# A change to a kernel

A Trainium2 kernel in Tile for eight cores. Each change is traced through the code before it is run; then its result is given, and at the end why.

## The inputs

From the reference program:

~~~python
D_MODEL = 2048
BATCH = 1
SEQ = 256
DEPTH = 1
MEM_LEN = 256
D_ATTN = D_MODEL // 2
D_POOL = D_MODEL - D_ATTN
DIFF_HEAD_DIM = 128
N_DIFF_HEADS = D_ATTN // (2 * DIFF_HEAD_DIM)
D_IN = 3 * D_ATTN + D_POOL
POOL_WINDOWS = (2, 4, 8, 16)
N_POOL_GROUPS = len(POOL_WINDOWS)
POOL_GROUP_DIM = D_POOL // N_POOL_GROUPS
N_XATTN_HEADS = 4
XATTN_HEAD_DIM = D_MODEL // N_XATTN_HEADS
D_FF = -(-8 * D_MODEL // (3 * 256)) * 256
Q_BLOCK = 128
EPS = 1e-6
NEG_INF = -1e30
kernel_name = "hymba_diffattn_pool_hybrid"
_drawn_inputs = setup_float32
def setup_float32(seed: int = 0) -> dict:
    key = jax.random.key(0)
    ks = jax.random.split(key, 24)
    def nrm(k, shape, s):
        return jax.random.normal(k, shape, jnp.float32) * s
    def gain(k, shape):
        return 1.0 + 0.02 * jax.random.normal(k, shape, jnp.float32)
    return {
        "x": nrm(ks[0], (BATCH, SEQ, D_MODEL), 1.0),
        "mem": nrm(ks[1], (BATCH, MEM_LEN, D_MODEL), 1.0),
        "norm_mix": gain(ks[2], (DEPTH, D_MODEL)),
        "w_in": nrm(ks[3], (DEPTH, D_MODEL, D_IN), D_MODEL ** -0.5),
        "lambda_q1": nrm(ks[4], (DEPTH, DIFF_HEAD_DIM), 0.1),
        "lambda_k1": nrm(ks[5], (DEPTH, DIFF_HEAD_DIM), 0.1),
        "lambda_q2": nrm(ks[6], (DEPTH, DIFF_HEAD_DIM), 0.1),
        "lambda_k2": nrm(ks[7], (DEPTH, DIFF_HEAD_DIM), 0.1),
        "subln": gain(ks[8], (DEPTH, 2 * DIFF_HEAD_DIM)),
        "pool_w": nrm(ks[9], (DEPTH, N_POOL_GROUPS, POOL_GROUP_DIM, POOL_GROUP_DIM), POOL_GROUP_DIM ** -0.5),
        "pool_scale": gain(ks[10], (DEPTH, D_POOL)),
        "w_o": nrm(ks[11], (DEPTH, D_MODEL, D_MODEL), D_MODEL ** -0.5),
        "norm_xattn": gain(ks[12], (DEPTH, D_MODEL)),
        "norm_mem": gain(ks[13], (DEPTH, D_MODEL)),
        "wq_x": nrm(ks[14], (DEPTH, D_MODEL, D_MODEL), D_MODEL ** -0.5),
        "wkv_x": nrm(ks[15], (DEPTH, D_MODEL, 2 * D_MODEL), D_MODEL ** -0.5),
        "wo_x": nrm(ks[16], (DEPTH, D_MODEL, D_MODEL), D_MODEL ** -0.5),
        "norm_ffn": gain(ks[17], (DEPTH, D_MODEL)),
        "w_gate": nrm(ks[18], (DEPTH, D_MODEL, D_FF), D_MODEL ** -0.5),
        "w_up": nrm(ks[19], (DEPTH, D_MODEL, D_FF), D_MODEL ** -0.5),
        "w_down": nrm(ks[20], (DEPTH, D_FF, D_MODEL), D_FF ** -0.5),
        "norm_final": gain(ks[21], (D_MODEL,)),
    }
def setup_float32(seed=0):
    import zlib
    import numpy as np
    out = dict(_drawn_inputs(seed))
    spreads = {}
    factors = {'norm_mix': 2.795,
     'lambda_q1': 7.738,
     'subln': 6.254,
     'pool_scale': 5.693,
     'norm_xattn': 8.0,
     'norm_mem': 8.0,
     'norm_ffn': 4.758,
     'norm_final': 2.764}
    for name, (base, spread) in spreads.items():
        noise = np.random.default_rng([zlib.crc32(name.encode()), seed]).standard_normal(out[name].shape)
        drawn = base * np.exp(spread * noise) if base else spread * noise
        out[name] = __import__('jax').numpy.asarray(drawn.astype(out[name].dtype))
    for name, factor in factors.items():
        out[name] = (out[name] * factor).astype(out[name].dtype)
    return out
def setup_inputs():
    return {k: jnp.asarray(v).astype(jnp.bfloat16) for k, v in setup_float32(0).items()}
~~~

## The kernel

This version passes the check below.

~~~python
import math
import numpy as np
import ml_dtypes
from concourse import mybir
import concourse.bass as bass
from concourse.libnrt import logical_to_physical_core_id
GROUP = [list(range(8))]
EPS = 1e-6
ALL = ("core_a", "core_b", "hbm")
AF = mybir.ActivationFunctionType
OP = mybir.AluOpType
AX = mybir.AxisListType
ET = mybir.EngineType
def input_shard_spec():
    return {
        "x": (None, None, ALL),
        "mem": (None, None, ALL),
        "norm_mix": (None, ALL),
        "norm_mem": (None, ALL),
        "norm_xattn": (None, ALL),
        "norm_ffn": (None, ALL),
        "norm_final": (ALL,),
        "wq_x": (None, None, ALL),
        "w_o": (None, None, ALL),
        "wo_x": (None, None, ALL),
        "w_gate": (None, None, ALL),
        "w_up": (None, None, ALL),
        "w_down": (None, None, ALL),
    }
def _consts():
    out = np.zeros((8, 128, 258), np.float32)
    outh = np.zeros((8, 128, 256), np.float32)
    a = np.arange(128)
    for r in range(8):
        h, j = r // 2, r % 2
        wl = (2, 4, 8, 16)[h]
        own = j * 128 + a
        for i in range(2):
            keys = i * 128 + a
            m = np.where(keys[None, :] <= own[:, None], 0.0, -1e30)
            out[r, :, i * 128:(i + 1) * 128] = m
            t = own[None, :]
            s = keys[:, None]
            cnt = np.minimum(t + 1, wl)
            A = np.where((s <= t) & (s > t - wl), 1.0 / cnt, 0.0) - (s == t)
            outh[r, :, i * 128:(i + 1) * 128] = A
        out[r, :, 256] = 1.0 - j
        out[r, :, 257] = j
    return out.astype(ml_dtypes.bfloat16), outh.astype(np.float16)
def kernel(tc, ins, outs):
    nc = tc.nc
    bf = mybir.dt.bfloat16
    f32 = mybir.dt.float32
    hf = mybir.dt.float16
    out = outs[0]
    KB = 1024
    cb, ch = _consts()
    cdram = nc.inline_tensor(cb, name="percore_consts")
    hdram = nc.inline_tensor(ch, name="percore_consts_h")
    pid = nc.partition_id()
    j = pid % 2
    jo = 1 - j
    h = pid // 2
    with tc.sbuf_pool(name="sb", bufs=1) as sb, tc.psum_pool(name="ps", bufs=4) as pp:
        cur = [108 * KB]
        def at(off, shape, dt, name):
            return sb.tile(shape, dt, name=name, tag=name, offset=off)
        def new(shape, dt, name):
            n = 4 if dt == f32 else 2
            for s in shape[1:]:
                n *= s
            n = (n + 31) // 32 * 32
            t = at(cur[0], shape, dt, name)
            cur[0] += n
            assert cur[0] <= 200 * KB, (name, cur[0])
            return t
        def bank(dt=f32, tag="bk"):
            return pp.tile([128, 512 if dt == f32 else 1024], dt, name="bank", tag=tag)
        def acc():
            return bank(f32, "acc")
        xs = at(0, [128, 2, 256], bf, "xs")
        ms = at(1 * KB, [128, 2, 256], bf, "ms")
        XTt = [at(8 * KB, [128, 8, 128], hf, "XT00"), at(10 * KB, [128, 8, 128], hf, "XT01"), at(12 * KB, [128, 8, 256], hf, "XT1")]
        XT = [[XTt[0][:], XTt[1][:]], [XTt[2][:, :, 0:128], XTt[2][:, :, 128:256]]]
        MT = [at((24 + 4 * z) * KB, [128, 8, 256], hf, f"MT{z}") for z in range(2)]
        wi = at(32 * KB, [128, 2, 2, 8, 256], bf, "wi")
        wk = at(48 * KB, [128, 2, 8, 256], bf, "wk")
        wv = at(56 * KB, [128, 2, 8, 256], bf, "wv")
        wo = at(76 * KB, [128, 16, 256], bf, "wo")
        wq = at(84 * KB, [128, 16, 256], bf, "wq")
        wox = at(92 * KB, [128, 16, 256], bf, "wox")
        Exs = new([128, 8, 4], bf, "Exs")
        Ems = new([128, 8, 4], bf, "Ems")
        E1p = new([128, 8, 256], hf, "E1p")
        E1a = new([128, 8, 256], hf, "E1a")
        E2a = new([128, 8, 256], hf, "E2a")
        E2b = new([128, 8, 256], hf, "E2b")
        E2s = new([128, 8, 4], bf, "E2s")
        E3 = [new([128, 8, 256], bf, f"E3{c}") for c in range(2)]
        E4a = new([128, 8, 256], bf, "E4a")
        E4b = new([128, 8, 256], bf, "E4b")
        E4s = new([128, 8, 4], bf, "E4s")
        E5 = [new([128, 8, 256], bf, f"E5{i}") for i in range(5)] + [new([64, 8, 256], bf, "E55")]
        E6 = [new([128, 8, w], bf, f"E6{c}") for c, w in enumerate((258, 130, 130))]
        ORA = new([128, 2, 512], hf, "ORA")
        ORB = new([128, 2, 512], hf, "ORB")
        Kr = new([128, 2, 256], hf, "Kr")
        PTr = new([128, 2, 128], hf, "PTr")
        qR = new([128, 2, 128], hf, "qR")
        cst = new([128, 258], bf, "cst")
        idt = new([128, 128], bf, "idt")
        csth = new([128, 256], hf, "csth")
        idh = new([128, 128], hf, "idh")
        mask = cst[:, 0:256]
        ident = idt[:]
        Apool = csth[:, 0:128], csth[:, 128:256]
        identh = idh[:]
        grow = new([8, 128], bf, "grow")
        gmx = new([128, 4], bf, "gmx")
        gT = new([128, 48], f32, "gT")
        gF = new([128, 256], bf, "gF")
        lamr = new([1, 4, 128], bf, "lamr")
        pw = new([128, 2, 256], bf, "pw")
        ones = new([128, 128], f32, "ones")
        onesb = new([128, 128], bf, "onesb")
        o2048 = new([128, 1], bf, "o2048")
        small = new([128, 96], f32, "small")
        sqa = new([128, 256], bf, "sqa")
        sqd = new([128, 256], bf, "sqd")
        diag = new([128, 2, 128], f32, "diag")
        rsB = new([128, 256], f32, "rsB")
        rsBm = new([128, 256], f32, "rsBm")
        x1 = new([128, 2, 256], f32, "x1")
        sq2 = new([128, 2, 256], bf, "sq2")
        sc = [0]
        def col(n=1):
            c = small[:, sc[0]:sc[0] + n]
            sc[0] += n
            return c
        SYNC = mybir.DependencyInfo(mybir.DependencyClass.Sync, mybir.DependencyReason.DATA)
        V, A, G, PE = nc.vector, nc.scalar, nc.gpsimd, nc.tensor
        recv = [*XTt, *MT, Exs, Ems, E1p, E1a, E2a, E2b, E2s, *E3, E4a, E4b, E4s, *E5, *E6, Kr, qR, PTr]
        x, mem = ins["x"], ins["mem"]
        wz = new([128, 256], bf, "wz")
        V.memset(wz[:], 0.0)
        V.memset(onesb[:], 1.0)
        G.affine_select(idt[:], onesb[:], [[1, 128]], OP.is_equal, 0.0, base=0, channel_multiplier=-1)
        with tc.collective(replica_groups=GROUP, shared_outs=[t[:] for t in recv] + [ORA[:, 1, :], ORB[:, 1, :]], sems=32) as cc, \
                tc.manual_schedule():
            S = list(cc.sems)
            si = [0]
            def bcast(dst, src, pat="R p f -> S p R f"):
                s = S[si[0]]
                si[0] += 1
                inc = cc.remote_dma_broadcast_einops(dst, src, remote_sem=s, repeat=pat)
                return lambda: cc.wait_inc(s, inc, acquire=[dst])
            def pairx(parts):
                ws = []
                for _ in parts:
                    ws.append(S[si[0]])
                    si[0] += 1
                for arm in tc.SwitchCoreId([ET.Pool], n=128):
                    ph = logical_to_physical_core_id(arm.logical ^ 1, arm.node_id_4)
                    for s, (dst, src) in zip(ws, parts):
                        cc.remote_dma(dst, src, remote_sem=s, pid=ph % 8, routing_id=arm.pa.rid, dma_engine_mask=0xffff)
                return [lambda s=s, dst=dst: cc.wait_inc(s, 16, acquire=[dst]) for s, (dst, src) in zip(ws, parts)]
            def ld(out_, in_, after=None, eng=nc.sync):
                i = eng.dma_start(out=out_, in_=in_)
                if after is not None:
                    tc.add_manual_dep(getattr(i, "ins", i), getattr(after, "ins", after).name, SYNC, reason="pace")
                return i
            ld2 = lambda o, i: ld(o, i, eng=nc.scalar)
            own = bass.ds(pid * 256, 256)
            ld(xs[:], x[0].rearrange("(t p) f -> p t f", p=128))
            ld2(gmx[:, 0:2], ins["norm_mix"][0].rearrange("(c p) -> p c", p=128))
            A.preload_act_table_set("natural_log_exp_and_others")
            ld2(gmx[:, 2:4], ins["norm_mem"][0].rearrange("(c p) -> p c", p=128))
            wiv = ins["w_in"][0].rearrange("(r z p) (s c) -> p r z s c", z=2, p=128, s=2)
            def ld_wi(z, s, q, after=None):
                ld(wi[:, z, s, 4 * q:4 * q + 4, :], wiv[:, 4 * q:4 * q + 4, z, s, bass.ds(j * 1024 + h * 256, 256)], after=after)
            ld_wi(0, 0, 0)
            ld_wi(0, 0, 1)
            wkvv = ins["wkv_x"][0].rearrange("(r z p) (s c) -> p r z s c", z=2, p=128, s=2)
            def ld_kv(s, z, q, after=None):
                ld((wk, wv)[s][:, z, 4 * q:4 * q + 4, :], wkvv[:, 4 * q:4 * q + 4, z, s, own], after=after)
            def warm(n):
                b = bank()
                for _ in range(n):
                    PE.matmul(b[:, 0:256], wz[:, 0:128], wz[:], start=True, stop=True)
            warm(4)
            V.memset(ones[:], 1.0)
            V.tensor_copy(idh[:], idt[:])
            V.memset(o2048[:], 1.0 / 2048.0)
            epsc, epsd, l08 = col(1), col(1), col(1)
            V.memset(epsc, EPS)
            V.memset(epsd, EPS / 256.0)
            V.memset(l08, math.log(0.8))
            f0 = col(2)
            def rsqrt(o_, i_, by16=False, bias=0.0):
                A.activation(o_, i_, AF.Ln, bias=epsd if by16 else epsc, scale=1.0 / 256.0 if by16 else 1.0)
                return A.activation(o_, o_, AF.Exp, scale=-0.5, bias=bias)
            def part_sq(src):
                p = col(2)
                A.activation(sqa[:], src[:, 0, :], AF.Square, scale=2048.0 ** -0.5, accum_out=p[:, 0:1])
                V.scalar_tensor_tensor(sqd[:], src[:, 1, :], 1.0 / 2048.0, src[:, 1, :], OP.mult, OP.mult, accum_out=p[:, 1:2])
                return p
            def send_sq(p, Es, hl):
                V.tensor_copy(hl[:, 0:2], p)
                V.tensor_tensor(hl[:, 2:4], p, hl[:, 0:2], OP.subtract)
                return bcast(Es[:], hl[:])
            def rstd(E, by16):
                ss, rs = col(2), col(2)
                V.reduce_sum(ss, E[:].rearrange("p r (l t) -> p t l r", l=2), AX.XY)
                rsqrt(rs, ss, by16)
                return rs
            def rowb(rs, c=1.0, out_=None):
                for t in range(2):
                    V.tensor_scalar(diag[:, t, :], ident, rs[:, t:t + 1], None, OP.mult)
                b = bank()
                for t in range(2):
                    PE.matmul(b[:, t * 128:(t + 1) * 128], ones[:], diag[:, t, :], start=True, stop=True)
                A.activation((out_ or rsB)[:], b[:, 0:256], AF.Copy, scale=c)
            def xpose(src, z):
                b = bank(bf)
                for t in range(2):
                    PE.transpose(b[:, t * 128:(t + 1) * 128], src[:, t, z * 128:(z + 1) * 128], ident)
                return b
            xsT = new([128, 2, 2, 128], hf, "xsT")
            hlx = new([128, 4], bf, "hlx")
            hlm = new([128, 4], bf, "hlm")
            msT = new([128, 2, 256], hf, "msT")
            V.tensor_scalar(gT[:, 0:2], gmx[:, 0:2], 1.0 / 16.0, None, OP.mult)
            wx = []
            px_ = part_sq(xs)
            for z in range(2):
                b = xpose(xs, z)
                V.tensor_scalar(xsT[:, z, 0, :], b[:, 0:128], gT[:, z:z + 1], None, OP.mult)
                gi = A.activation(xsT[:, z, 1, :], b[:, 128:256], AF.Copy, scale=gT[:, z:z + 1])
                if z == 0:
                    for t in range(2):
                        wx.append(bcast(XTt[t][:], xsT[:, 0, t, :]))
                else:
                    wx.append(bcast(XTt[2][:], xsT[:, 1, :, :].rearrange("p t f -> p (t f)")))
            wx.append(send_sq(px_, Exs, hlx))
            ld_wi(1, 0, 0, after=gi)
            ld_wi(1, 0, 1)
            ld(ms[:], mem[0].rearrange("(t p) f -> p t f", p=128))
            for z in range(2):
                for q in range(2):
                    ld_wi(z, 1, q)
            ld2(cst[:], cdram[bass.ds(pid, 1), :, :].rearrange("a p f -> p (a f)"))
            for i, n in enumerate(("lambda_q1", "lambda_k1", "lambda_q2", "lambda_k2")):
                ld(lamr[:, i, :], ins[n][0:1, :], eng=G)
            for n, r in (("subln", 4), ("norm_xattn", 0), ("norm_ffn", 2)):
                ld(grow[r:r + 2, :], ins[n][0].rearrange("(a b) -> a b", b=128), eng=G)
            ld(grow[6:8, :], ins["pool_scale"][0, bass.ds(h * 256, 256)].rearrange("(a b) -> a b", b=128), eng=G)
            warm(6)
            bqk = [acc(), acc()]
            bvu = [acc(), acc()]
            def sp2(ap):
                return ap.rearrange("p (t f) -> p t f", f=128)
            def mm_qk(z, r0, r1, ts, ms_=(0, 1)):
                for t in ts:
                    for m in ms_:
                        for r in range(r0, r1):
                            PE.matmul(bqk[m][:, t * 128:(t + 1) * 128], wi[:, z, 0, r, m * 128:(m + 1) * 128], XT[z][t][:, r, :],
                                      start=z == 0 and r == 0 and t == 0, stop=z == 1 and r == 7 and t == 1)
            def mm_vu(z, r0, r1):
                for t in range(2):
                    for r in range(r0, r1):
                        PE.matmul(bvu[t][:, 0:256], XT[z][t][:, r, :], wi[:, z, 1, r, :], start=z == 0 and r == 0, stop=z == 1 and r == 7)
            for w in wx:
                w()
            mm_qk(0, 0, 8, (0,))
            mm_qk(0, 0, 8, (1,))
            warm(3)
            mm_qk(1, 0, 4, (0, 1))
            rsx = rstd(Exs, True)
            rowb(rsx, 128.0 ** -0.25)
            for m in range(2):
                mm_qk(1, 4, 8, (0, 1), (m,))
                gi = V.tensor_tensor(ORA[:, 0, m * 256:(m + 1) * 256], bqk[m][:, 0:256], rsB[:], OP.mult)
                if m == 0:
                    gi0 = gi
            (w_a,) = pairx([(ORA[:, 1, :], ORA[:, 0, :])])
            ld(csth[:], hdram[bass.ds(pid, 1), :, :].rearrange("a p f -> p (a f)"), after=gi0)
            ld(pw[:], ins["pool_w"][0, bass.ds(h, 1), :, :].rearrange("a (t p) f -> p (a t) f", p=128))
            mm_vu(0, 0, 4)
            w_ms = send_sq(part_sq(ms), Ems, hlm)
            V.tensor_scalar(gT[:, 16:18], gmx[:, 2:4], 1.0 / 16.0, None, OP.mult)
            bmt = [xpose(ms, z) for z in range(2)]
            A.activation(msT[:, 0, :], bmt[0][:, 0:256], AF.Copy, scale=gT[:, 16:17])
            w_m0 = bcast(MT[0][:], msT[:, 0, :])
            lt = at(104 * KB + 512, [1, 2, 128], f32, "lt")
            lv = lamr[:].rearrange("p (a b) f -> p a b f", b=2)
            V.tensor_tensor(lt[:], lv[:, :, 0, :], lv[:, :, 1, :], OP.mult)
            ls, le, nlam = col(2), col(2), col(1)
            V.reduce_sum(ls[0:1, :], lt[:], AX.X)
            mm_vu(0, 4, 8)
            bs = [bank(), bank()]
            P = at(100 * KB, [128, 2, 256], hf, "P")
            mx, sm, rc = col(2), col(2), col(2)
            oraf = ORA[:].rearrange("p a f -> p (a f)")
            orbf = ORB[:].rearrange("p a f -> p (a f)")
            for m in range(2):
                PE.matmul(bs[m][:, 0:256], ident, mask, start=True, stop=False)
            w_a()
            w_ms()
            for m in range(2):
                PE.matmul(bs[m][:, 0:256], oraf[:, bass.ds(j * 640 + m * 256, 128)], oraf[:, bass.ds(jo * 512 + m * 256, 256)], start=False, stop=True)
            wg0 = at(101 * KB + 512, [128, 256], hf, "wg0")
            wgt = at(102 * KB, [128, 256], hf, "wgt")
            po = at(101 * KB, [128, 2, 128], hf, "po")
            for m in range(2):
                V.reduce_max(mx[:, m:m + 1], bs[m][:, 0:256], AX.X, negate=True)
                A.activation(P[:, m, :], bs[m][:, 0:256], AF.Exp, bias=mx[:, m:m + 1], scale=1.0, accum_out=sm[:, m:m + 1])
            V.tensor_scalar(msT[:, 1, :], bmt[1][:, 0:256], gT[:, 17:18], None, OP.mult)
            rsm = rstd(Ems, True)
            mm_vu(1, 0, 4)
            bl = bank()
            PE.matmul(bl[:, 0:2], ones[0:1, :], ls[0:1, :], start=True, stop=True)
            A.activation(le, bl[:, 0:2], AF.Exp)
            mm_vu(1, 4, 8)
            for t in range(2):
                V.tensor_scalar(diag[:, t, :], ident, rsm[:, t:t + 1], None, OP.mult)
            go = [A.activation(ORB[:, 0, t * 256:(t + 1) * 256], bvu[t][:, 0:256], AF.Copy, scale=rsx[:, t:t + 1]) for t in range(2)]
            V.tensor_copy(f0, cst[:, 256:258])
            V.reciprocal(rc[:, 0:1], sm[:, 0:1])
            V.tensor_scalar(wg0[:], P[:, 0, :], rc[:, 0:1], None, OP.mult)
            V.scalar_tensor_tensor(nlam, le[:, 1:2], -0.2, le[:, 0:1], OP.add, OP.subtract)
            V.reciprocal(rc[:, 1:2], sm[:, 1:2])
            V.tensor_tensor(rc[:, 1:2], rc[:, 1:2], nlam, OP.mult)
            V.scalar_tensor_tensor(wgt[:], P[:, 1, :], rc[:, 1:2], wg0[:], OP.mult, OP.add)
            (w_b,) = pairx([(ORB[:, 1, :], ORB[:, 0, :])])
            wov = ins["w_o"][0].rearrange("(k p) c -> p k c", p=128)
            def ld_wo(q, n, after=None):
                ld(wo[:, 4 * q:4 * q + 4 * n, :], wov[:, 4 * q:4 * q + 4 * n, :], after=after)
            wqv = ins["wq_x"][0].rearrange("(r z p) c -> p r z c", p=128, z=2)
            wqt = wq[:].rearrange("p (r z) c -> p r z c", z=2)
            def ld_wq(z, r0, r1, after=None):
                ld(wqt[:, r0:r1, z, :], wqv[:, r0:r1, z, :], after=after)
            ld_wo(2, 2, after=gi0)
            ld_wo(0, 1)
            ld_wo(1, 1, after=go[0])
            ld_kv(0, 0, 0)
            ld_kv(0, 0, 1)
            kvb = [acc() for _ in range(4)]
            def proj_k(z, r0, r1):
                for t in range(2):
                    for r in range(r0, r1):
                        PE.matmul(kvb[t][:, 0:256], wk[:, z, r, t * 128:(t + 1) * 128], MT[z][:, r, :], start=z == 0 and r == 0, stop=z == 1 and r == 7)
            def proj_v(z, r0, r1):
                for r in range(r0, r1):
                    for t in range(2):
                        PE.matmul(kvb[2 + t][:, 0:256], MT[z][:, r, t * 128:(t + 1) * 128], wv[:, z, r, :], start=z == 0 and r == 0, stop=z == 1 and r == 7)
            brm = bank()
            for t in range(2):
                PE.matmul(brm[:, t * 128:(t + 1) * 128], ones[:], diag[:, t, :], start=True, stop=True)
            A.copy(rsBm[:], brm[:, 0:256])
            wT = at(102 * KB + 512, [128, 2, 128], hf, "wT")
            bt = bank(hf)
            for t in range(2):
                PE.transpose(bt[:, t * 128:(t + 1) * 128], wgt[:, t * 128:(t + 1) * 128], identh)
            V.tensor_copy(wT[:], sp2(bt[:, 0:256]))
            gp = bank(bf)
            PE.transpose(gp[:, 0:8], grow[:], ident[0:8, 0:8])
            V.tensor_copy(gT[:, 34:40], gp[:, 2:8])
            V.tensor_scalar(gT[:, 32:34], gp[:, 0:2], 1.0 / 16.0, None, OP.mult)
            w_b()
            bp = [bank(), bank()]
            for c in range(2):
                for t in range(2):
                    PE.matmul(bp[c][:, 0:128], orbf[:, bass.ds(jo * 512 + t * 256 + c * 128, 128)], Apool[t], start=t == 0, stop=t == 1)
                (V.tensor_copy, A.copy)[c](po[:, c, :], bp[c][:, 0:128])
            bo = bank()
            for d in range(2):
                for t in range(2):
                    PE.matmul(bo[:, d * 128:(d + 1) * 128], orbf[:, bass.ds(j * 512 + t * 256 + d * 128, 128)], wT[:, t, :], start=t == 0, stop=t == 1)
            sqo = at(103 * KB, [128, 2, 128], bf, "sqo")
            A.activation(sqo[:], sp2(bo[:, 0:256]), AF.Square, scale=1.0 / 16.0)
            bm = [bank(), bank()]
            M1 = new([128, 2, 256], hf, "M1")
            for d in range(2):
                for c in range(2):
                    PE.matmul(bm[d][:, 0:128], pw[:, c, d * 128:(d + 1) * 128], po[:, c, :], start=c == 0, stop=c == 1)
                gi = V.tensor_scalar(M1[:, 0, d * 128:(d + 1) * 128], bm[d][:, 0:128], gT[:, 38 + d:39 + d], None, OP.mult)
            w1p = bcast(E1p[:], M1[:, 0, :])
            og = at(KB * 104 + 512, [128, 2, 128], f32, "og")
            rsO = at(103 * KB + 512, [128, 128], f32, "rsO")
            for d in range(2):
                V.tensor_scalar(og[:, d, :], bo[:, d * 128:(d + 1) * 128], gT[:, 36 + d:37 + d], None, OP.mult)
            warm(4)
            bss = bank()
            for d in range(2):
                PE.matmul(bss[:, 0:128], onesb[:], sqo[:, d, :], start=d == 0, stop=d == 1)
            rsqrt(rsO[:], bss[:, 0:128], bias=l08)
            gi = V.tensor_tensor(sp2(M1[:, 1, :]), og[:], rsO[:].unsqueeze(1).to_broadcast([128, 2, 128]), OP.mult)
            w1a = bcast(E1a[:], M1[:, 1, :])
            ld_wq(0, 0, 8, after=gi)
            ld_wq(1, 0, 8)
            w_m0()
            proj_k(0, 0, 4)
            M2 = new([128, 2, 256], hf, "M2")
            hl2 = new([128, 4], bf, "hl2")
            E1pv = E1p[:].rearrange("p r (s f) -> p (r s) f", s=2)
            E1av = E1a[:].rearrange("p r (s f) -> p (r s) f", s=2)
            def ssqs(sq_, hl, Es):
                bq2 = bank()
                for t in range(2):
                    for c in range(2):
                        PE.matmul(bq2[:, t:t + 1], sq_[:, c, t * 128:(t + 1) * 128], o2048[:], start=c == 0, stop=c == 1)
                V.tensor_copy(hl[:, 0:2], bq2[:, 0:2])
                gi = V.tensor_tensor(hl[:, 2:4], bq2[:, 0:2], hl[:, 0:2], OP.subtract)
                return bcast(Es[:], hl[:]), gi
            x1g = at(80 * KB, [128, 2, 256], f32, "x1g")
            bb = [bank(), bank()]
            w1p()
            w1a()
            for ct in range(2):
                cs = slice(ct * 128, (ct + 1) * 128)
                for t in range(2):
                    PE.matmul(bb[ct][:, t * 128:(t + 1) * 128], xs[:, t, cs], ident, start=t == 0, stop=False)
                for hh in range(4):
                    for d in range(2):
                        PE.matmul(bb[ct][:, 0:256], wo[:, 8 + 2 * hh + d, cs], E1pv[:, 4 * hh + d:4 * hh + d + 3:2, :], start=False, stop=False)
            ws = []
            for ct in range(2):
                cs = slice(ct * 128, (ct + 1) * 128)
                for hh in range(4):
                    for d in range(2):
                        PE.matmul(bb[ct][:, 0:256], wo[:, 2 * hh + d, cs], E1av[:, 4 * hh + d:4 * hh + d + 3:2, :], start=False, stop=hh == 3 and d == 1)
                gM = V.tensor_scalar(M2[:, ct, :], bb[ct][:, 0:256], gT[:, 32 + ct:33 + ct], None, OP.mult)
                A.activation(sq2[:, ct, :], bb[ct][:, 0:256], AF.Square)
                ws.append(bcast((E2a, E2b)[ct][:], M2[:, ct, :]))
            w, gi = ssqs(sq2, hl2, E2s)
            ws.append(w)
            proj_k(0, 4, 8)
            w_m1 = bcast(MT[1][:], msT[:, 1, :])
            for ct in range(2):
                A.copy(x1[:, ct, :], bb[ct][:, 0:256])
                V.tensor_scalar(x1g[:, ct, :], x1[:, ct, :], gT[:, 34 + ct:35 + ct], None, OP.mult)
            for w in ws:
                w()
            w_m1()
            for z in range(2):
                ld_kv(0, 1, z, after=gM)
            woxv = ins["wo_x"][0].rearrange("(r z p) c -> p r z c", p=128, z=2)
            woxt = wox[:].rearrange("p (r z) c -> p r z c", z=2)
            def ld_wox(q, after=None):
                ld(woxt[:, :, q, :], woxv[:, :, q, :], after=after)
            qL = at(16 * KB, [128, 2, 128], hf, "qL")
            qS = at(17 * KB, [128, 2, 128], hf, "qS")
            qb = [bank() for _ in range(2)]
            for c, E in enumerate((E2a, E2b)):
                for r in range(8):
                    for d in range(2):
                        PE.matmul(qb[d][:, 0:256], wq[:, 2 * r + c, d * 128:(d + 1) * 128], E[:, r, 0:256],
                                  start=c == 0 and r == 0, stop=c == 1 and r == 7)
            for d in range(2):
                gi = V.tensor_copy(qS[:, d, :], qb[d][:, bass.ds(jo * 128, 128)])
                A.copy(qL[:, d, :], qb[d][:, bass.ds(j * 128, 128)])
            (w_q,) = pairx([(qR[:], qS[:])])
            rs2 = rstd(E2s, True)
            scl, scl2 = col(1), col(1)
            V.tensor_scalar(scl, rs2[:, 0:1], f0[:, 0:1], 512.0 ** -0.5, OP.mult, OP.mult)
            V.tensor_scalar(scl2, rs2[:, 1:2], f0[:, 1:2], 512.0 ** -0.5, OP.mult, OP.mult)
            V.tensor_tensor(scl, scl, scl2, OP.add)
            ld_kv(1, 0, 0, after=gi)
            ld_kv(1, 0, 1)
            proj_k(1, 0, 4)
            proj_k(1, 4, 8)
            Ko = new([128, 2, 256], hf, "Ko")
            for t in range(2):
                gi = V.tensor_tensor(Ko[:, t, :], kvb[t][:, 0:256], rsBm[:], OP.mult)
                if t == 0:
                    ld_kv(1, 1, 0, after=gi)
                    ld_kv(1, 1, 1)
                    ld_wox(0)
                    ld_wox(1)
            (w_k,) = pairx([(Kr[:], Ko[:])])
            proj_v(0, 0, 5)
            w_k()
            w_q()
            gu = [at(32 * KB, [128, 2, 16, 256], bf, "gu0"), at(48 * KB, [128, 2, 16, 448], bf, "gu1")]
            gv = ins["w_gate"][0].rearrange("(r z p) c -> p r z c", p=128, z=2)
            uv = ins["w_up"][0].rearrange("(r z p) c -> p r z c", p=128, z=2)
            def ld_gu(i, k, up, r0, r1, after=None):
                c0, c1 = ((0, 256), (256, 704))[i]
                ld(gu[i][:, up, :, :].rearrange("p (r z) c -> p r z c", z=2)[:, r0:r1, k, :], (uv if up else gv)[:, r0:r1, k, c0:c1], after=after)
            bS = bank()
            for d in range(4):
                kk = Ko[:, d, :] if d < 2 else Kr[:, d - 2, :]
                qq = qL[:, d, :] if d < 2 else qR[:, d - 2, :]
                PE.matmul(bS[:, 0:256], qq, kk, start=d == 0, stop=d == 3)
            mx2, sm2 = col(1), col(1)
            V.reduce_max(mx2, bS[:, 0:256], AX.X)
            V.tensor_scalar(mx2, mx2, scl, -1.0, OP.mult, OP.mult)
            px = at(18 * KB, [128, 256], hf, "px")
            pn = at(18 * KB + 512, [128, 256], hf, "pn")
            A.activation(px[:], bS[:, 0:256], AF.Exp, bias=mx2, scale=scl, accum_out=sm2)
            V.reciprocal(sm2, sm2)
            V.tensor_scalar(pn[:], px[:], sm2, None, OP.mult)
            proj_v(0, 5, 8)
            proj_v(1, 0, 5)
            bt3 = bank(hf)
            for t in range(2):
                PE.transpose(bt3[:, t * 128:(t + 1) * 128], pn[:, t * 128:(t + 1) * 128], identh)
            pT = at(19 * KB, [128, 2, 128], hf, "pT")
            gi = V.tensor_copy(pT[:], sp2(bt3[:, 0:256]))
            (w_p,) = pairx([(PTr[:], pT[:])])
            ld_gu(0, 0, 0, 0, 8, after=gi)
            proj_v(1, 5, 8)
            Vo = new([128, 2, 256], hf, "Vo")
            A.activation(Vo[:, 0, :], kvb[2][:, 0:256], AF.Copy, scale=rsm[:, 0:1])
            V.tensor_scalar(Vo[:, 1, :], kvb[3][:, 0:256], rsm[:, 1:2], None, OP.mult)
            M3 = at(20 * KB, [128, 2, 2, 128], bf, "M3")
            b3 = [bank(), bank()]
            for s, pt in ((0, pT), (1, PTr)):
                if s == 1:
                    w_p()
                for c in range(2):
                    for t in range(2):
                        PE.matmul(b3[c][:, s * 128:(s + 1) * 128], Vo[:, t, c * 128:(c + 1) * 128], pt[:, t, :], start=s == 0 and t == 0, stop=s == 1 and t == 1)
            ws = []
            V.tensor_copy(M3[:, 0, 0, :], b3[0][:, 0:128])
            A.copy(M3[:, 1, 0, :], b3[1][:, 0:128])
            V.tensor_copy(M3[:, 0, 1, :], b3[0][:, 128:256])
            gi = A.copy(M3[:, 1, 1, :], b3[1][:, 128:256])
            for c in range(2):
                ws.append(bcast(E3[c][:], M3[:, c, :, :].rearrange("p a f -> p (a f)")))
            for w in ws:
                w()
            ld_gu(0, 1, 0, 0, 8, after=gi)
            ld_gu(0, 0, 1, 0, 4)
            x2 = at(84 * KB, [128, 2, 256], f32, "x2")
            x2b = at(86 * KB, [128, 2, 256], bf, "x2b")
            M4 = at(87 * KB, [128, 2, 256], bf, "M4")
            hl4 = new([128, 4], bf, "hl4")
            warm(18)
            b4 = [bank(), bank()]
            for c, ct, r0, r1 in ((0, 0, 0, 8), (0, 1, 0, 4), (1, 0, 0, 8), (0, 1, 4, 8), (1, 1, 0, 8)):
                for r in range(r0, r1):
                    w, E = wox[:, 2 * r + c, ct * 128:(ct + 1) * 128], E3[c]
                    st, sp = c == 0 and r == 0, c == 1 and r == 7
                    if r % 2 == 0:
                        PE.matmul(b4[ct][:, 0:256], w, E[:, r, :], start=st, stop=sp)
                    else:
                        PE.matmul(b4[ct][:, 0:128], w, E[:, r, 128:256], start=st, stop=False)
                        PE.matmul(b4[ct][:, 128:256], w, E[:, r, 0:128], start=False, stop=sp)
            ws = []
            for ct in range(2):
                gi = V.scalar_tensor_tensor(M4[:, ct, :], b4[ct][:, 0:256], gT[:, 34 + ct:35 + ct], x1g[:, ct, :], OP.mult, OP.add)
                ws.append(bcast((E4a, E4b)[ct][:], M4[:, ct, :]))
            for ct in range(2):
                V.tensor_tensor(x2[:, ct, :], b4[ct][:, 0:256], x1[:, ct, :], OP.add)
                A.activation(sq2[:, ct, :], x2[:, ct, :], AF.Square)
            warm(10)
            w, gs_ = ssqs(sq2, hl4, E4s)
            ws.append(w)
            for ct in range(2):
                A.copy(x2b[:, ct, :], x2[:, ct, :])
            parts = [(0, 0, 256), (1, 0, 128), (1, 128, 256)]
            by = [bank() for _ in parts]
            for n, (t, c0, c1) in enumerate(parts):
                for ct in range(c0 // 128, c1 // 128):
                    PE.matmul(by[n][:, ct * 128 - c0:(ct + 1) * 128 - c0], x2b[:, ct, t * 128:(t + 1) * 128], ident, start=ct * 128 == c0, stop=False)
            for w in ws:
                w()
            ld_gu(0, 0, 1, 4, 8, after=gi)
            ld_gu(0, 1, 1, 0, 4)
            ld_gu(0, 1, 1, 4, 8, after=gs_)
            for up in range(2):
                for k in range(2):
                    for q in range(2):
                        ld_gu(1, k, up, 4 * q, 4 * q + 4)
            wd = at(0, [128, 5, 8, 256], bf, "wd")
            wdl = at(20 * KB, [64, 8, 256], bf, "wdl")
            wdv = ins["w_down"][0].rearrange("(R f) c -> R f c", f=704)
            for i in range(5):
                ld(wd[:, i, :, :], wdv[:, i * 128:(i + 1) * 128, :].rearrange("R p c -> p R c"))
            ld(wdl[:], wdv[:, 640:704, :].rearrange("R p c -> p R c"))
            ld(gF[:], ins["norm_final"][:].unsqueeze(0).to_broadcast([128, 256]))
            E4 = (E4a, E4b)
            gs = at(24 * KB, [128, 2, 256], f32, "gs")
            us = at(26 * KB, [128, 2, 256], f32, "us")
            sg = at(28 * KB, [128, 2, 256], f32, "sg")
            hid = at(88 * KB, [128, 6, 256], bf, "hid")
            def hidden(i, bg, bu, n=128):
                z = i % 2
                V.tensor_tensor(gs[0:n, z, :], bg, rsB[0:n, :], OP.mult)
                A.activation(sg[0:n, z, :], gs[0:n, z, :], AF.Silu)
                V.tensor_tensor(us[0:n, z, :], bu, rsB[128 - n:128, :], OP.mult)
                V.tensor_tensor(hid[0:n, i, :], us[0:n, z, :], sg[0:n, z, :], OP.mult)
                bcast(E5[i][:], hid[0:n, i, :])()
            def prj(b, ws_, c):
                for r in range(8):
                    PE.matmul(b[:, 0:256], ws_(2 * r + c), E4[c][:, r, 0:256], start=c == 0 and r == 0, stop=c == 1 and r == 7)
            def wsel(q, up, c0):
                return lambda k: (gu[0] if q == 0 else gu[1])[:, up, k, c0:c0 + 128]
            for q in range(2):
                bg, bu = [acc(), acc()], [acc(), acc()]
                for c in range(2):
                    for z in range(2):
                        prj(bg[z], wsel(q, 0, z * 128), c)
                if q == 0:
                    rs4 = rstd(E4s, False)
                    rowb(rs4)
                    A.preload_act_table_set("silu_and_others")
                for z in range(2):
                    for c in range(2):
                        prj(bu[z], wsel(q, 1, z * 128), c)
                    hidden(2 * q + z, bg[z][:, 0:256], bu[z][:, 0:256])
            gc = at(100 * KB, [128, 16, 128], bf, "gc")
            for up in range(2):
                V.tensor_copy(gc[:, :, up * 64:(up + 1) * 64], gu[1][:, up, :, 384:448])
            bg, bu, bl2 = acc(), acc(), acc()
            for b, w in ((bg, wsel(2, 0, 256)), (bu, wsel(2, 1, 256))):
                for c in range(2):
                    prj(b, w, c)
            hidden(4, bg[:, 0:256], bu[:, 0:256])
            for c in range(2):
                prj(bl2, lambda k: gc[:, k, :], c)
            hidden(5, bl2[0:64, 0:256], bl2[64:128, 0:256], 64)
            A.preload_act_table_set("natural_log_exp_and_others")
            def down(n, i):
                t, c0, c1 = parts[n]
                for r in range(8):
                    w = wd[:, i, r, c0:c1] if i < 5 else wdl[:, r, c0:c1]
                    PE.matmul(by[n][:, 0:c1 - c0], E5[i][:, r, t * 128:(t + 1) * 128], w, start=False, stop=i == 5 and r == 7)
            for i in range(4):
                for n in range(3):
                    down(n, i)
            M6 = [at(82 * KB + 544 * n, [128, c1 - c0 + 2], bf, f"M6{n}") for n, (t, c0, c1) in enumerate(parts)]
            yo = at(92 * KB, [128, 2, 8, 256], bf, "yo")
            p6 = col(4)
            V.memset(M6[2][:, 129:130], 0.0)
            ws = []
            for n, (t, c0, c1) in enumerate(parts):
                down(n, 4)
                down(n, 5)
                w = c1 - c0
                V.tensor_tensor(M6[n][:, 0:w], by[n][:, 0:w], gF[:, c0:c1], OP.mult)
                tot = p6[:, n:n + 1]
                A.activation(sqa[:, 0:w], by[n][:, 0:w], AF.Square, scale=2048.0 ** -0.5, accum_out=tot)
                V.tensor_copy(M6[n][:, w:w + 1], tot)
                if n < 2:
                    V.tensor_tensor(M6[n][:, w + 1:w + 2], tot, M6[n][:, w:w + 1], OP.subtract)
                ws.append(bcast(E6[n][:], M6[n][:]))
            ssy = col(3)
            ws[0]()
            V.reduce_sum(ssy[:, 0:1], E6[0][:, :, 256:258], AX.XY)
            rsqrt(ssy[:, 0:1], ssy[:, 0:1])
            for hh in range(2):
                rs_ = slice(4 * hh, 4 * hh + 4)
                V.tensor_scalar(yo[:, 0, rs_, :], E6[0][:, rs_, 0:256], ssy[:, 0:1], None, OP.mult)
            ws[1]()
            V.reduce_sum(ssy[:, 1:2], E6[1][:, :, 128:130], AX.XY)
            V.tensor_scalar(ssy[:, 1:2], ssy[:, 1:2], EPS, None, OP.add)
            ws[2]()
            V.reduce_sum(ssy[:, 2:3], E6[2][:, :, 128:129], AX.XY)
            A.activation(ssy[:, 2:3], ssy[:, 2:3], AF.Ln, bias=ssy[:, 1:2])
            A.activation(ssy[:, 2:3], ssy[:, 2:3], AF.Exp, scale=-0.5)
            for p, r0, r1 in ((0, 0, 3), (1, 0, 3), (0, 3, 5), (1, 3, 8)):
                V.tensor_scalar(yo[:, 1, r0:r1, 128 * p:128 * p + 128], E6[1 + p][:, r0:r1, 0:128], ssy[:, 2:3], None, OP.mult)
            A.activation(yo[:, 1, 5:8, 0:128], E6[1][:, 5:8, 0:128], AF.Copy, scale=ssy[:, 2:3])
        for t, r0, r1, eng in ((0, 0, 4, nc.sync), (0, 4, 8, nc.sync), (1, 0, 3, nc.sync), (1, 3, 8, nc.scalar)):
            eng.dma_start(out=out[0, t * 128:(t + 1) * 128, r0 * 256:r1 * 256], in_=yo[:, t, r0:r1, :].rearrange("p r f -> p (r f)"))
~~~

## The check

Each version is built for the chip and then run in the instruction-level simulator with its race detector on. The run must end, and the outputs must be finite and agree with the reference within bounds. A version can fail by a data race, a semaphore race, a deadlock, NaN or inf, wrong values, a read of memory that it has not written, or a refusal by the build. The simulator fills memory that was never written with NaN and refuses most reads of bytes that still belong to an earlier tile. Tile gives a tile its slot at its first write; tiles of one tag take their slots in the order in which the code first writes them, while other ready work may be reordered; a deadlock over slots is found when the kernel is built.

## Change 1, to the kernel above

~~~diff
--- before.py
+++ after.py
@@ -320,6 +320,10 @@
             bl = bank()
             PE.matmul(bl[:, 0:2], ones[0:1, :], ls[0:1, :], start=True, stop=True)
             A.activation(le, bl[:, 0:2], AF.Exp)
+            gp = bank(bf)
+            PE.transpose(gp[:, 0:8], grow[:], ident[0:8, 0:8])
+            V.tensor_copy(gT[:, 34:40], gp[:, 2:8])
+            V.tensor_scalar(gT[:, 32:34], gp[:, 0:2], 1.0 / 16.0, None, OP.mult)
             mm_vu(1, 4, 8)
             for t in range(2):
                 V.tensor_scalar(diag[:, t, :], ident, rsm[:, t:t + 1], None, OP.mult)
@@ -362,10 +366,6 @@
             for t in range(2):
                 PE.transpose(bt[:, t * 128:(t + 1) * 128], wgt[:, t * 128:(t + 1) * 128], identh)
             V.tensor_copy(wT[:], sp2(bt[:, 0:256]))
-            gp = bank(bf)
-            PE.transpose(gp[:, 0:8], grow[:], ident[0:8, 0:8])
-            V.tensor_copy(gT[:, 34:40], gp[:, 2:8])
-            V.tensor_scalar(gT[:, 32:34], gp[:, 0:2], 1.0 / 16.0, None, OP.mult)
             w_b()
             bp = [bank(), bank()]
             for c in range(2):
@@ -383,7 +383,10 @@
             for d in range(2):
                 for c in range(2):
                     PE.matmul(bm[d][:, 0:128], pw[:, c, d * 128:(d + 1) * 128], po[:, c, :], start=c == 0, stop=c == 1)
-                gi = V.tensor_scalar(M1[:, 0, d * 128:(d + 1) * 128], bm[d][:, 0:128], gT[:, 38 + d:39 + d], None, OP.mult)
+                if d == 0:
+                    V.tensor_scalar(M1[:, 0, 0:128], bm[0][:, 0:128], gT[:, 38:39], None, OP.mult)
+                else:
+                    A.activation(M1[:, 0, 128:256], bm[1][:, 0:128], AF.Copy, scale=gT[:, 39:40])
             w1p = bcast(E1p[:], M1[:, 0, :])
             og = at(KB * 104 + 512, [128, 2, 128], f32, "og")
             rsO = at(103 * KB + 512, [128, 128], f32, "rsO")
@@ -397,7 +400,7 @@
             gi = V.tensor_tensor(sp2(M1[:, 1, :]), og[:], rsO[:].unsqueeze(1).to_broadcast([128, 2, 128]), OP.mult)
             w1a = bcast(E1a[:], M1[:, 1, :])
             ld_wq(0, 0, 8, after=gi)
-            ld_wq(1, 0, 8)
+            ld_wq(1, 0, 4)
             w_m0()
             proj_k(0, 0, 4)
             M2 = new([128, 2, 256], hf, "M2")
@@ -416,25 +419,30 @@
             bb = [bank(), bank()]
             w1p()
             w1a()
+            def p2(ct, att, hs):
+                E, k0 = (E1av, 0) if att else (E1pv, 8)
+                for hh in hs:
+                    for d in range(2):
+                        PE.matmul(bb[ct][:, 0:256], wo[:, k0 + 2 * hh + d, ct * 128:(ct + 1) * 128], E[:, 4 * hh + d:4 * hh + d + 3:2, :],
+                                  start=False, stop=att == 1 and hh == 3 and d == 1)
             for ct in range(2):
-                cs = slice(ct * 128, (ct + 1) * 128)
-                for t in range(2):
-                    PE.matmul(bb[ct][:, t * 128:(t + 1) * 128], xs[:, t, cs], ident, start=t == 0, stop=False)
-                for hh in range(4):
-                    for d in range(2):
-                        PE.matmul(bb[ct][:, 0:256], wo[:, 8 + 2 * hh + d, cs], E1pv[:, 4 * hh + d:4 * hh + d + 3:2, :], start=False, stop=False)
+                for t in range(2):
+                    PE.matmul(bb[ct][:, t * 128:(t + 1) * 128], xs[:, t, ct * 128:(ct + 1) * 128], ident, start=t == 0, stop=False)
+            p2(0, 0, range(4))
+            p2(1, 0, range(2))
             ws = []
             for ct in range(2):
-                cs = slice(ct * 128, (ct + 1) * 128)
-                for hh in range(4):
-                    for d in range(2):
-                        PE.matmul(bb[ct][:, 0:256], wo[:, 2 * hh + d, cs], E1av[:, 4 * hh + d:4 * hh + d + 3:2, :], start=False, stop=hh == 3 and d == 1)
-                gM = V.tensor_scalar(M2[:, ct, :], bb[ct][:, 0:256], gT[:, 32 + ct:33 + ct], None, OP.mult)
+                if ct == 1:
+                    p2(1, 0, range(2, 4))
+                p2(ct, 1, range(4))
+                gM_ = V.tensor_scalar(M2[:, ct, :], bb[ct][:, 0:256], gT[:, 32 + ct:33 + ct], None, OP.mult)
+                if ct == 0:
+                    gM = gM_
                 A.activation(sq2[:, ct, :], bb[ct][:, 0:256], AF.Square)
                 ws.append(bcast((E2a, E2b)[ct][:], M2[:, ct, :]))
+            proj_k(0, 4, 8)
             w, gi = ssqs(sq2, hl2, E2s)
             ws.append(w)
-            proj_k(0, 4, 8)
             w_m1 = bcast(MT[1][:], msT[:, 1, :])
             for ct in range(2):
                 A.copy(x1[:, ct, :], bb[ct][:, 0:256])
@@ -442,8 +450,12 @@
             for w in ws:
                 w()
             w_m1()
+            ld_wq(1, 4, 8, after=gM)
+            for q in range(2):
+                ld_kv(0, 1, q)
             for z in range(2):
-                ld_kv(0, 1, z, after=gM)
+                for q in range(2):
+                    ld_kv(1, z, q)
             woxv = ins["wo_x"][0].rearrange("(r z p) c -> p r z c", p=128, z=2)
             woxt = wox[:].rearrange("p (r z) c -> p r z c", z=2)
             def ld_wox(q, after=None):
@@ -465,17 +477,14 @@
             V.tensor_scalar(scl, rs2[:, 0:1], f0[:, 0:1], 512.0 ** -0.5, OP.mult, OP.mult)
             V.tensor_scalar(scl2, rs2[:, 1:2], f0[:, 1:2], 512.0 ** -0.5, OP.mult, OP.mult)
             V.tensor_tensor(scl, scl, scl2, OP.add)
-            ld_kv(1, 0, 0, after=gi)
-            ld_kv(1, 0, 1)
+            gq = gi
             proj_k(1, 0, 4)
             proj_k(1, 4, 8)
             Ko = new([128, 2, 256], hf, "Ko")
             for t in range(2):
                 gi = V.tensor_tensor(Ko[:, t, :], kvb[t][:, 0:256], rsBm[:], OP.mult)
                 if t == 0:
-                    ld_kv(1, 1, 0, after=gi)
-                    ld_kv(1, 1, 1)
-                    ld_wox(0)
+                    ld_wox(0, after=gi)
                     ld_wox(1)
             (w_k,) = pairx([(Kr[:], Ko[:])])
             proj_v(0, 0, 5)
@@ -514,18 +523,18 @@
             A.activation(Vo[:, 0, :], kvb[2][:, 0:256], AF.Copy, scale=rsm[:, 0:1])
             V.tensor_scalar(Vo[:, 1, :], kvb[3][:, 0:256], rsm[:, 1:2], None, OP.mult)
             M3 = at(20 * KB, [128, 2, 2, 128], bf, "M3")
-            b3 = [bank(), bank()]
+            b3 = [[bank(), bank()] for _ in range(2)]
+            ws = []
             for s, pt in ((0, pT), (1, PTr)):
                 if s == 1:
                     w_p()
                 for c in range(2):
                     for t in range(2):
-                        PE.matmul(b3[c][:, s * 128:(s + 1) * 128], Vo[:, t, c * 128:(c + 1) * 128], pt[:, t, :], start=s == 0 and t == 0, stop=s == 1 and t == 1)
-            ws = []
-            V.tensor_copy(M3[:, 0, 0, :], b3[0][:, 0:128])
-            A.copy(M3[:, 1, 0, :], b3[1][:, 0:128])
-            V.tensor_copy(M3[:, 0, 1, :], b3[0][:, 128:256])
-            gi = A.copy(M3[:, 1, 1, :], b3[1][:, 128:256])
+                        PE.matmul(b3[s][c][:, 0:128], Vo[:, t, c * 128:(c + 1) * 128], pt[:, t, :], start=t == 0, stop=t == 1)
+                    if c == 0:
+                        V.tensor_copy(M3[:, c, s, :], b3[s][c][:, 0:128])
+                    else:
+                        gi = A.copy(M3[:, c, s, :], b3[s][c][:, 0:128])
             for c in range(2):
                 ws.append(bcast(E3[c][:], M3[:, c, :, :].rearrange("p a f -> p (a f)")))
             for w in ws:
@@ -554,32 +563,10 @@
             for ct in range(2):
                 V.tensor_tensor(x2[:, ct, :], b4[ct][:, 0:256], x1[:, ct, :], OP.add)
                 A.activation(sq2[:, ct, :], x2[:, ct, :], AF.Square)
-            warm(10)
-            w, gs_ = ssqs(sq2, hl4, E4s)
-            ws.append(w)
-            for ct in range(2):
-                A.copy(x2b[:, ct, :], x2[:, ct, :])
-            parts = [(0, 0, 256), (1, 0, 128), (1, 128, 256)]
-            by = [bank() for _ in parts]
-            for n, (t, c0, c1) in enumerate(parts):
-                for ct in range(c0 // 128, c1 // 128):
-                    PE.matmul(by[n][:, ct * 128 - c0:(ct + 1) * 128 - c0], x2b[:, ct, t * 128:(t + 1) * 128], ident, start=ct * 128 == c0, stop=False)
             for w in ws:
                 w()
             ld_gu(0, 0, 1, 4, 8, after=gi)
             ld_gu(0, 1, 1, 0, 4)
-            ld_gu(0, 1, 1, 4, 8, after=gs_)
-            for up in range(2):
-                for k in range(2):
-                    for q in range(2):
-                        ld_gu(1, k, up, 4 * q, 4 * q + 4)
-            wd = at(0, [128, 5, 8, 256], bf, "wd")
-            wdl = at(20 * KB, [64, 8, 256], bf, "wdl")
-            wdv = ins["w_down"][0].rearrange("(R f) c -> R f c", f=704)
-            for i in range(5):
-                ld(wd[:, i, :, :], wdv[:, i * 128:(i + 1) * 128, :].rearrange("R p c -> p R c"))
-            ld(wdl[:], wdv[:, 640:704, :].rearrange("R p c -> p R c"))
-            ld(gF[:], ins["norm_final"][:].unsqueeze(0).to_broadcast([128, 256]))
             E4 = (E4a, E4b)
             gs = at(24 * KB, [128, 2, 256], f32, "gs")
             us = at(26 * KB, [128, 2, 256], f32, "us")
@@ -599,9 +586,36 @@
                 return lambda k: (gu[0] if q == 0 else gu[1])[:, up, k, c0:c0 + 128]
             for q in range(2):
                 bg, bu = [acc(), acc()], [acc(), acc()]
-                for c in range(2):
+                if q == 0:
+                    prj(bg[0], wsel(q, 0, 0), 0)
+                    w, gs_ = ssqs(sq2, hl4, E4s)
+                    for ct in range(2):
+                        A.copy(x2b[:, ct, :], x2[:, ct, :])
+                    w()
+                    ld_gu(0, 1, 1, 4, 8, after=gs_)
+                    for up in range(2):
+                        for k in range(2):
+                            for rh in range(2):
+                                ld_gu(1, k, up, 4 * rh, 4 * rh + 4)
+                    wd = at(0, [128, 5, 8, 256], bf, "wd")
+                    wdl = at(20 * KB, [64, 8, 256], bf, "wdl")
+                    wdv = ins["w_down"][0].rearrange("(R f) c -> R f c", f=704)
+                    for i in range(5):
+                        ld(wd[:, i, :, :], wdv[:, i * 128:(i + 1) * 128, :].rearrange("R p c -> p R c"))
+                    ld(wdl[:], wdv[:, 640:704, :].rearrange("R p c -> p R c"))
+                    ld(gF[:], ins["norm_final"][:].unsqueeze(0).to_broadcast([128, 256]))
+                    prj(bg[1], wsel(q, 0, 128), 0)
+                    parts = [(0, 0, 256), (1, 0, 128), (1, 128, 256)]
+                    by = [bank() for _ in parts]
+                    for n, (t, c0, c1) in enumerate(parts):
+                        for ct in range(c0 // 128, c1 // 128):
+                            PE.matmul(by[n][:, ct * 128 - c0:(ct + 1) * 128 - c0], x2b[:, ct, t * 128:(t + 1) * 128], ident, start=ct * 128 == c0, stop=False)
                     for z in range(2):
-                        prj(bg[z], wsel(q, 0, z * 128), c)
+                        prj(bg[z], wsel(q, 0, z * 128), 1)
+                else:
+                    for c in range(2):
+                        for z in range(2):
+                            prj(bg[z], wsel(q, 0, z * 128), c)
                 if q == 0:
                     rs4 = rstd(E4s, False)
                     rowb(rs4)
@@ -627,17 +641,14 @@
                 for r in range(8):
                     w = wd[:, i, r, c0:c1] if i < 5 else wdl[:, r, c0:c1]
                     PE.matmul(by[n][:, 0:c1 - c0], E5[i][:, r, t * 128:(t + 1) * 128], w, start=False, stop=i == 5 and r == 7)
-            for i in range(4):
-                for n in range(3):
-                    down(n, i)
+            for n, i in ((0, 0), (0, 1), (1, 0), (2, 0), (1, 1), (2, 1), (0, 2), (0, 3)):
+                down(n, i)
             M6 = [at(82 * KB + 544 * n, [128, c1 - c0 + 2], bf, f"M6{n}") for n, (t, c0, c1) in enumerate(parts)]
             yo = at(92 * KB, [128, 2, 8, 256], bf, "yo")
             p6 = col(4)
             V.memset(M6[2][:, 129:130], 0.0)
-            ws = []
-            for n, (t, c0, c1) in enumerate(parts):
-                down(n, 4)
-                down(n, 5)
+            def send_y(n):
+                t, c0, c1 = parts[n]
                 w = c1 - c0
                 V.tensor_tensor(M6[n][:, 0:w], by[n][:, 0:w], gF[:, c0:c1], OP.mult)
                 tot = p6[:, n:n + 1]
@@ -645,18 +656,27 @@
                 V.tensor_copy(M6[n][:, w:w + 1], tot)
                 if n < 2:
                     V.tensor_tensor(M6[n][:, w + 1:w + 2], tot, M6[n][:, w:w + 1], OP.subtract)
-                ws.append(bcast(E6[n][:], M6[n][:]))
+                return bcast(E6[n][:], M6[n][:])
             ssy = col(3)
-            ws[0]()
+            down(0, 4)
+            down(0, 5)
+            w_y = send_y(0)
+            w_y()
             V.reduce_sum(ssy[:, 0:1], E6[0][:, :, 256:258], AX.XY)
             rsqrt(ssy[:, 0:1], ssy[:, 0:1])
             for hh in range(2):
                 rs_ = slice(4 * hh, 4 * hh + 4)
                 V.tensor_scalar(yo[:, 0, rs_, :], E6[0][:, rs_, 0:256], ssy[:, 0:1], None, OP.mult)
-            ws[1]()
+            for n, i in ((1, 2), (2, 2), (1, 3), (2, 3), (1, 4), (1, 5)):
+                down(n, i)
+            w_y1 = send_y(1)
+            down(2, 4)
+            down(2, 5)
+            w_y2 = send_y(2)
+            w_y1()
             V.reduce_sum(ssy[:, 1:2], E6[1][:, :, 128:130], AX.XY)
             V.tensor_scalar(ssy[:, 1:2], ssy[:, 1:2], EPS, None, OP.add)
-            ws[2]()
+            w_y2()
             V.reduce_sum(ssy[:, 2:3], E6[2][:, :, 128:129], AX.XY)
             A.activation(ssy[:, 2:3], ssy[:, 2:3], AF.Ln, bias=ssy[:, 1:2])
             A.activation(ssy[:, 2:3], ssy[:, 2:3], AF.Exp, scale=-0.5)
~~~

### Trace

1. The hunks in order.
 - `gp` (tag `bk`) and its two `gT` writes move up, next to `bl`.
 - `M1[:, 0, 128:256]` is now written by ScalarE.
 - `ld_wq(1, 0, 8)` is cut to rows 0..3; `ld_wq(1, 4, 8, after=gM)` comes later.
 - The `bb` matmuls go through `p2`; `gM` becomes the first `M2` write; `proj_k(0, 4, 8)` moves before `ssqs`.
 - All `wv` loads move up; `ld_wox(0)` takes the pacing edge.
 - `b3` grows from two banks to four.
 - `ssqs` for `E4s`, `x2b`, `by`, the later `gu` loads, `wd`, `wdl` and `gF` move into the `q == 0` branch; `warm(10)` goes.
 - The `down` calls are reordered, `send_y` is added, and the waits become `w_y`, `w_y1`, `w_y2`.

2. `gp`: are its inputs written? `grow` gets four DMAs on the gpsimd queue (rows 4:6, 0:2, 2:4, 6:8), all issued before `warm(6)`. No wait stands before them that depends on `gp`. The output `gT[:, 32:40]` is disjoint from `gT[:, 0:2]` and `gT[:, 16:18]`. Its readers (`gT[:, 38:39]`, 36, 32, 34) all come later. The operands are complete.

3. `bk` slots, four of them. First writes around the move run `bmt0, bmt1, bs0, bs1, bl, gp, brm, bt, bp0, bp1, bo, bm0, bm1, warm, bss, bb0, bb1`.
 - `bl` needs one bank freed, such as `bmt[0]` by the ScalarE copy into `msT[:, 0, :]`, which precedes it.
 - `gp` needs one more freed, such as `bmt[1]` by `V.tensor_scalar(msT[:, 1, :], ...)`, which stands before `rsm`, hence earlier on VectorE than `gp`'s own copies.
 - `brm` and `bt` need two more freed, such as the `bs` pair by `reduce_max` and the `Exp`.
 - `bp1` needs one more freed, such as `gp` by two VectorE ops already in the queue.
 - `bss` needs one of `bo`, `bm0`, `bm1` and the warm bank freed; even `bo` is read only by `sqo` and by `og`, both written above `bss`.
 - `bb0` and `bb1` each need one more of these, or `bss`, freed; `bm1` is now read by ScalarE before its `rsqrt`.
 No later instruction has to run for an earlier slot, so no cycle forms.

4. `A.activation(M1[:, 0, 128:256], bm[1][:, 0:128], AF.Copy, scale=gT[:, 39:40])`: ScalarE may read PSUM, and the Trainium skill's ScalarE page allows a per-partition pointer scale. Two engines write disjoint halves of `M1[:, 0, :]`, and `bcast(E1p[:], M1[:, 0, :])` reads both, so it carries both dependencies. The lost `gi` is set again by the `M1[:, 1, :]` write before `after=gi` uses it.

5. `wq`: is any row read unwritten? The loads cover z=0 rows 0..7, z=1 rows 0..3, then z=1 rows 4..7. The last is traced before the `qb` loop, whose `c == 1` trips read `wq[:, 2*r+1, ...]`, so the read follows the load as a dependency. `wq` spans 84–92 KB; `x1g` spans 80–82 KB and does not touch it.

6. `p2` by hand. For each `ct` the identity pair opens the bank: t=0 with `start=True`, t=1 without, which overwrites because its bits were cleared.
 - `ct=0`: pool hh 0..3, then attention hh 0..3.
 - `ct=1`: pool 0..1, later pool 2..3, then attention 0..3.
 Indices are `wo` 8..15 for pool and 0..7 for attention, as removed. The last slice is `13:16:2`, giving 13 and 15. `stop` fires only at attention hh=3, d=1. Each `ct` has its own bank, so the interleaving clears nothing.
 `x1g` lies over `wo` rows 8..11. Is it written while pool matmuls for `ct=1` remain? Its `tensor_scalar` is traced after both `ct` trips, so every read of `wo` is an earlier access to be released. That closes it.

7. `wk` and `wv`: `ld_kv(0, 1, q)` gives both halves of z=1, and the four `ld_kv(1, z, q)` fill all of `wv` before `proj_v(0, 0, 5)`. The bytes 56–64 KB had no earlier owner. `gq` is unused.
 `proj_k(0, 4, 8)` uses `MT[0]` after `w_m0()` and the acc banks 0 and 1 already open; `ssqs` is in another bank.

8. `b3`: each `[s][c]` is its own bank with `start=t == 0`. The slots come from `qb0, qb1, bS, bt3`. Their readers (`qS`/`qL` copies, `reduce_max` and `Exp`, `pT`) are all earlier. `M3[:, c, s, :]` receives the same four products. `w_p()` still stands before the `PTr` matmuls, and own `pT` was sent before it. After the loop `gi` is the s=1, c=1 copy.

9. The `E4` part. The removed block held the `E4s` wait; does `rstd(E4s, False)` keep one? `w()` follows `ssqs` inside the branch, before `rs4`. Cores send `E4a` and `E4b` before waiting on them, and `E4s` afterwards, the same everywhere, so no ring of waits appears.
 `prj(bg[0], wsel(0, 0, 0), 0)` reads `up=0`, z=0 rows, loaded by `ld_gu(0, 0, 0, 0, 8)`. The `up=1` rows arrive through three loads plus `ld_gu(0, 1, 1, 4, 8)`, before `bu`. The inner loop uses `rh`, so `q` survives; `c0` in `wsel` is a bound argument.
 `bg[0]` has c=0, then other banks, then c=1 with no new `start`. The acc order remains `bg0, bg1, bu0, bu1`.

10. `bk` in that region: `warm, b4[0], b4[1], bq2, by0, by1, by2, rowb`. `b4` is freed by the `M4` and `x2` ops, and `rowb` takes `bq2`'s slot after the two `hl4` ops. `by` holds three to the end and nothing asks for a fifth. `x2b` is written before its matmuls, and `x2b` precedes the Silu preload on ScalarE, as do `Ln` and `Exp` of `rs4`.
 `wd` covers 0–20 KB and `wdl` 20–24 KB. The old owners, among them `xs`, `XT`, `qL`, `pT` and `M3`, have their last readers earlier.

11. `down`: n=0 gets i = 0,1,2,3,4,5; n=1 gets 0,1,2,3,4,5; n=2 gets 0,1,2,3,4,5. `stop` comes at i=5 last in each. `send_y(0)` reads bank `by[0]` while TensorE goes on in `by[1]` and `by[2]`: different banks. Within `by[n]` the VectorE and ScalarE reads share a bank, and Tile's bank-level dependencies serialise them.

12. Semaphores: 4 (`wx`), `w_a`, `w_ms`, `w_m0`, `w_b` make 8; `E1` 10; `E2` 13; `w_m1` 14; q, k, p 17; `E3` 19; `E4` 22; `E5` 28; `E6` 31. All fit the 32, one each. `w_y` waits on a send every core makes before it waits. `yo[:, 0]` reads `E6[0]` after `w_y`, and parts 1 and 2 read after `w_y1` and `w_y2`.

13. Weighing: no place led to a failure. The riskiest new access is the split `wq` load whose tail is paced after `gM`; the `qb` loop below it in trace order closes it. Next comes `E4s`, closed by `w()` before `rstd`. The remaining risk lies in how `wait_inc` and fixed offsets are built, which is not printed. The forecast is that the version should pass.

Verdict before the run: it passes the check (chance of passing: 88 in 100).

### Result

The version passed the check.

## Why change 1 passed

A near version read memory that it had not written, or went out of bounds:

~~~text
concourse.bass_interp.WorkerFailure: Worker process crashed during simulation: 1 (exit code 1), 2 (exit code 1), 3 (exit code 1), 4 (exit code 1), 5 (exit code 1), 6 (exit code 1), 7 (exit code 1), 8 (exit code 1)
Worker 1 raised RuntimeError: Attempt to read data for sbuf tensor E50_132 (id: 31) accessed memory that's uninitialized
(The other workers' errors are in this exception's `raised`, and on stderr.)
~~~

From that version to this one:

~~~diff
--- before.py
+++ after.py
@@ -596,6 +596,6 @@
                     for up in range(2):
                         for k in range(2):
-                            for q in range(2):
-                                ld_gu(1, k, up, 4 * q, 4 * q + 4)
+                            for rh in range(2):
+                                ld_gu(1, k, up, 4 * rh, 4 * rh + 4)
                     wd = at(0, [128, 5, 8, 256], bf, "wd")
                     wdl = at(20 * KB, [64, 8, 256], bf, "wdl")
~~~

It could most easily have broken in the loop `for q in range(2):`, because change 1 moves the `gu` loads inside it. That trip still needs its own `q` for `wsel(q, 0, 128)`, for `if q == 0:` before `rstd(E4s, False)`, and for `hidden(2 * q + z, ...)`. The line that keeps it right is `for rh in range(2):`, which leaves the outer name alone.

The near version wrote `for q in range(2):` there, and a Python loop variable keeps its last value, so `q` was 1 for the rest of the first trip. That trip and the next then both called `hidden` with 2 and 3, so `E5[0]` and `E5[1]` were never broadcast. `down(0, 0)` reads `E5[0]` first, and the message names it: tile `E50`, "memory that's uninitialized".

By the code, the near version's first trip also skipped `rowb(rs4)` and, after its first `prj`, took its gate and up-projection weights from `gu[1]`, but the run stopped before any output could show either. In the passing version the calls are `hidden` 0 to 5, so all six `E5` tiles are filled before `down`. The deciding rule is Python scoping in the code; the message shows the unwritten read.

On a chip. No chip run of this version is shown, and a pass in the simulator leaves that open.

The trace in hindsight. The forecast was right. Step 9 decided it: "The inner loop uses `rh`, so `q` survives" is the exact difference from the near version, although step 13 ranked the split `wq` load as riskier. Recounted: the bank order in steps 3, 8 and 10 with four slots, the overlap of `x1g` with `wo` rows 8 to 11, `down` covering i = 0 to 5 for each part, and 31 semaphores of 32. The pass shows that, in the simulator, the doubt left in step 13 about how `wait_inc` and the fixed offsets are built led to no failure here.

To carry over. When code is moved inside a Python loop that unrolls a kernel, check that no inner loop reuses the outer loop's variable, and list the indices that later calls then get, to see that every tile read afterwards is still written.
